# A change to a kernel

A Trainium2 kernel in Tile for eight cores. Each change is traced through the code before it is run; then its result is given, and at the end why.

## The inputs

From the reference program:

~~~python
D_MODEL = 1024
BATCH = 1
SEQ = 512
DEPTH = 1
ML_HEADS = 4
ML_HEAD_DIM = 128
ML_WIDTH = ML_HEADS * ML_HEAD_DIM
ML_CHUNK = 64
CONV_WIDTH = 4
AT_HEADS = 8
AT_HEAD_DIM = 64
AT_WIDTH = AT_HEADS * AT_HEAD_DIM
MIX_WIDTH = ML_WIDTH + AT_WIDTH
MOBA_BLOCK = 256
MOBA_TOPK = 3
MOBA_QCHUNK = 64
EPS = 1e-6
PROJ_SIZES = (2 * ML_WIDTH, ML_WIDTH, ML_WIDTH, ML_WIDTH, ML_HEADS, ML_HEADS, AT_WIDTH, AT_WIDTH, AT_WIDTH, AT_WIDTH)
PROJ_WIDTH = 4 * ML_WIDTH + ML_WIDTH + 2 * ML_HEADS + 4 * AT_WIDTH
kernel_name = 'hybrid_mlstm_moba_alibi'
_drawn_inputs = setup_float32
def setup_float32(seed: int = 0) -> dict:
    key = jax.random.key(0)
    ks = jax.random.split(key, 12)
    f32 = jnp.float32
    x = jax.random.normal(ks[0], (BATCH, SEQ, D_MODEL), f32)
    norm_w = 1.0 + 0.05 * jax.random.normal(ks[1], (DEPTH, D_MODEL), f32)
    w_in = jax.random.normal(ks[2], (DEPTH, D_MODEL, PROJ_WIDTH), f32) * D_MODEL ** -0.5
    b_igate = 0.1 * jax.random.normal(ks[3], (DEPTH, ML_HEADS), f32)
    b_fgate = jnp.linspace(3.0, 6.0, ML_HEADS, dtype=f32)[None, :] + 0.1 * jax.random.normal(ks[4], (DEPTH, ML_HEADS), f32)
    conv_w = jax.random.normal(ks[5], (DEPTH, CONV_WIDTH, 2 * ML_WIDTH), f32) * CONV_WIDTH ** -0.5
    conv_b = 0.02 * jax.random.normal(ks[6], (DEPTH, 2 * ML_WIDTH), f32)
    mlstm_norm_w = 1.0 + 0.05 * jax.random.normal(ks[7], (DEPTH, ML_WIDTH), f32)
    q_norm_w = 1.0 + 0.05 * jax.random.normal(ks[8], (DEPTH, AT_HEAD_DIM), f32)
    k_norm_w = 1.0 + 0.05 * jax.random.normal(ks[9], (DEPTH, AT_HEAD_DIM), f32)
    w_out = jax.random.normal(ks[10], (DEPTH, MIX_WIDTH, D_MODEL), f32) * MIX_WIDTH ** -0.5
    return {'x': x, 'norm_w': norm_w, 'w_in': w_in, 'b_igate': b_igate, 'b_fgate': b_fgate,
            'conv_w': conv_w, 'conv_b': conv_b, 'mlstm_norm_w': mlstm_norm_w,
            'q_norm_w': q_norm_w, 'k_norm_w': k_norm_w, 'w_out': w_out}
def setup_float32(seed=0):
    import zlib
    import numpy as np
    out = dict(_drawn_inputs(seed))
    spreads = {}
    factors = {'b_igate': 200.0, 'conv_b': 7.187, 'mlstm_norm_w': 3.007, 'q_norm_w': 8.0, 'k_norm_w': 8.0}
    for name, (base, spread) in spreads.items():
        noise = np.random.default_rng([zlib.crc32(name.encode()), seed]).standard_normal(out[name].shape)
        drawn = base * np.exp(spread * noise) if base else spread * noise
        out[name] = __import__('jax').numpy.asarray(drawn.astype(out[name].dtype))
    for name, factor in factors.items():
        out[name] = (out[name] * factor).astype(out[name].dtype)
    return out
def setup_inputs():
    return {k: jnp.asarray(v).astype(jnp.bfloat16) for k, v in setup_float32(0).items()}
~~~

## The kernel

This version passes the check below.

~~~python
import concourse.bass as bass
from concourse import mybir
BF = mybir.dt.bfloat16
F32 = mybir.dt.float32
OP = mybir.AluOpType
AF = mybir.ActivationFunctionType
ET = mybir.EngineType
NEG = -1e30
EPS = 1e-6
LNEXP = "natural_log_exp_and_others"
EXPTANH = "exp_and_others"
def input_shard_spec():
    return {"w_out": (None, None, ("core_a", "core_b", "hbm"))}
def _bc(col, n):
    return col.unsqueeze(2).broadcast_to([128, col.shape[1], n])
class _Arm:
    def __init__(self, tc, sb, ps, C, ins, pid, emit):
        self.tc, self.nc, self.sb, self.psp, self.C, self.ins, self.pid, self.emit = tc, tc.nc, sb, ps, C, ins, pid, emit
    def ps(self, shape, dt, name):
        return self.psp.tile(shape, dt, name=name, tag="b", bufs=6)
    def t(self, shape, dt, name):
        return self.sb.tile(shape, dt, name=name)
    def warm(self, n, w=512):
        for _ in range(n):
            self.nc.tensor.matmul(self.C["pw"][:, 0:w], self.C["ones"][:], self.C["wz"][:, 0:w], start=True, stop=True)
    def cols(self, rows, n, name):
        nc = self.nc
        pv = self.ps([128, n], BF, "p" + name)
        nc.tensor.transpose(pv[:], rows[0:n, :], self.C["ident"][0:n, 0:n])
        c = self.t([128, n], F32, name)
        nc.vector.tensor_copy(c[:], pv[:])
        return c
    def front(self):
        nc, C, xt = self.nc, self.C, self.C["xt"]
        xT = self.xT = self.t([128, 8, 512], BF, "xT")
        ss = self.ss = self.t([128, 4], F32, "ss")
        ja = self.t([128, 1024], BF, "ja")
        jd = self.t([128, 1024], BF, "jd")
        self.warm(5)
        nw = self.cols(C["rows"], 8, "nwc")
        def square(i, eng):
            if eng == 0:
                nc.scalar.activation(ja[:], xt[:, i, :], AF.Square, accum_out=ss[:, i:i + 1])
            else:
                nc.vector.tensor_tensor_reduce(jd[:], xt[:, i, :], xt[:, i, :], 1.0, 0.0, OP.mult, OP.add, ss[:, i:i + 1])
        square(0, 0)
        square(1, 1)
        for hf in range(2):
            pts = [self.ps([128, 4, 256], BF, f"pt{hf}{b}") for b in range(2)]
            for u in range(2):
                for k in range(8):
                    nc.tensor.transpose(pts[k % 2][:, k // 2, u * 128:(u + 1) * 128], xt[:, 2 * hf + u, k * 128:(k + 1) * 128], C["ident"][:])
            for k in range(8):
                dst, src = xT[:, k, hf * 256:(hf + 1) * 256], pts[k % 2][:, k // 2, :]
                if k % 2 == 0:
                    nc.scalar.mul(dst, src, nw[:, k:k + 1])
                else:
                    nc.vector.tensor_scalar_mul(dst, src, nw[:, k:k + 1])
        self.warm(6)
        square(2, 0)
        square(3, 1)
        L = self.t([128, 4], F32, "L")
        rs = self.rs = self.t([128, 4], F32, "rs")
        nc.scalar.activation(L[:], ss[:], AF.Ln, bias=C["eps"][:], scale=1.0 / 1024)
        nc.scalar.activation(rs[:], L[:], AF.Exp, scale=-0.5)
    def halve(self):
        hrs = self.t([128, 4], F32, "hrs")
        self.nc.gpsimd.tensor_scalar_mul(hrs[:], self.rs[:], 0.5)
        return hrs
    def arm(self, sb, pid):
        self.sb, self.pid = sb, pid
        return self
    def proj_cm(self, w, name, mid=None, at=1):
        p = self.ps([128, 512], F32, name)
        for k in range(8):
            self.nc.tensor.matmul(p[:], w[:, k, :], self.xT[:, k, :], start=(k == 0), stop=(k == 7))
            if mid and k == at:
                mid()
        return p
    def proj_tm(self, w, i, n, name):
        p = self.ps([128, n], F32, name)
        for k in range(8):
            self.nc.tensor.matmul(p[:], self.xT[:, k, i * 128:(i + 1) * 128], w[:, k, :], start=(k == 0), stop=(k == 7))
        return p
    def finish(self, y, i, scale, eng):
        nc = self.nc
        pt = self.ps([128, 128], BF, "pty")
        nc.tensor.transpose(pt[:], y, self.C["ident"][:])
        dst = self.C["send"][:, i, :]
        if eng == 0:
            nc.scalar.mul(dst, pt[:], scale)
        else:
            nc.vector.tensor_scalar_mul(dst, pt[:], scale)
        self.emit(i)
def _mlstm(A, load_wout):
    tc, nc, C, ins, pid = A.tc, A.nc, A.C, A.ins, A.pid
    w_in = ins["w_in"]
    def sect(off):
        return w_in[0, :, bass.ds(pid * 128 + off, 128)].rearrange("(k p) c -> p k c", p=128)
    wv = A.t([128, 8, 136], BF, "wv")
    wq = A.t([128, 8, 128], BF, "wq")
    wk = A.t([128, 8, 128], BF, "wk")
    woz = A.t([128, 8, 256], BF, "woz")
    cb = A.t([1, 2, 128], BF, "cb")
    gb = A.t([128, 8], BF, "gb")
    rows = A.t([16, 128], BF, "rowsm")
    nc.sync.dma_start(out=wv[:, :, 128:136], in_=w_in[0, :, 2560:2568].rearrange("(k p) c -> p k c", p=128))
    nc.sync.dma_start(out=wv[:, :, 0:128], in_=sect(1024))
    nc.sync.dma_start(out=gb[:, 0:4], in_=ins["b_igate"][0:1, :].broadcast_to([128, 4]))
    nc.sync.dma_start(out=gb[:, 4:8], in_=ins["b_fgate"][0:1, :].broadcast_to([128, 4]))
    nc.sync.dma_start(out=rows[0:4, :], in_=ins["conv_w"][0, :, bass.ds(pid * 128, 128)])
    nc.sync.dma_start(out=rows[4:8, :], in_=ins["conv_w"][0, :, bass.ds(pid * 128 + 512, 128)])
    nc.sync.dma_start(out=wq[:], in_=sect(0))
    nc.sync.dma_start(out=rows[8:9, :], in_=ins["mlstm_norm_w"][0:1, bass.ds(pid * 128, 128)])
    nc.sync.dma_start(out=cb[:], in_=ins["conv_b"][0:1, :].rearrange("o (h c) -> o h c", h=2)[:, :, bass.ds(pid * 128, 128)])
    nc.sync.dma_start(out=wk[:], in_=sect(512))
    nc.sync.dma_start(out=woz[:, :, 0:128], in_=sect(1536))
    nc.sync.dma_start(out=woz[:, :, 128:256], in_=sect(2048))
    load_wout()
    ident, ones, identF, onesF, trilF, zer = (C[n] for n in ("ident", "ones", "identF", "onesF", "trilF", "zer"))
    idb = identF[:].unsqueeze(1).broadcast_to([128, 4, 128])
    vb = A.t([128, 4, 129], BF, "vb")
    nc.gpsimd.memset(vb[:, :, 128:129], 1.0)
    xps = [A.t([128, 516], BF, f"xp{n}") for n in range(2)]
    for n in range(2):
        nc.gpsimd.memset(xps[n][:, 0:4], 0.0)
    rs = A.rs
    hrs = A.halve()
    wq4 = A.t([128, 1], F32, "wq4")
    dg = A.t([128, 8, 128], BF, "dg")
    g = A.t([128, 2, 4], F32, "g")
    gbd = gb[:].rearrange("p (a b) -> p a b", a=2)[:, :, bass.ds(pid, 1)].rearrange("p a b -> p (a b)")
    for i in range(4):
        pv = A.proj_tm(wv, i, 136, "pvt")
        if i == 0:
            dgR = A.t([128, 4, 128], F32, "dgR")
            nc.vector.tensor_mul(dgR[:], idb, _bc(rs[:], 128))
        gd = pv[:, 128:136].rearrange("p (a b) -> p a b", a=2)[:, :, bass.ds(pid, 1)].rearrange("p a b -> p (a b)")
        nc.vector.scalar_tensor_tensor(g[:, :, i], gd, rs[:, i:i + 1], gbd, OP.mult, OP.add)
        nc.scalar.mul(vb[:, i, 0:128], pv[:, 0:128], rs[:, i:i + 1])
        if i == 3:
            cols = A.cols(rows, 9, "mc")
            for n in range(8):
                nc.gpsimd.tensor_scalar_mul(dg[:, n, :], ident[:], cols[:, n:n + 1])
            nc.gpsimd.tensor_scalar_mul(wq4[:], cols[:, 8:9], 0.25)
    gi, gf = g[:, 0, :], g[:, 1, :]
    nf = A.t([128, 4], F32, "nf")
    nc.vector.scalar_tensor_tensor(nf[:], gf, -1.0, gf, OP.mult, OP.max)
    nc.scalar.activation(nf[:], nf[:], AF.Exp, scale=-1.0)
    nc.scalar.activation(nf[:], nf[:], AF.Ln, bias=1.0)
    lf = A.t([128, 4], F32, "lf")
    nc.vector.scalar_tensor_tensor(lf[:], gf, 0.0, nf[:], OP.min, OP.subtract)
    lc = A.t([128, 4], F32, "lc")
    nc.vector.tensor_tensor_scan(lc[:], lf[:], zer[:, 0:4], 0.0, OP.add, OP.add)
    pR = A.ps([128, 512], F32, "pR")
    nc.tensor.matmul(pR[:], onesF[:], dgR[:].rearrange("p a b -> p (a b)"), start=True, stop=True)
    rsb = A.t([128, 512], F32, "rsb")
    nc.scalar.copy(rsb[:], pR[:])
    nc.scalar.preload_act_table_set(EXPTANH)
    bc = A.t([128, 4], F32, "bc")
    ac = A.t([128, 4], F32, "ac")
    dgA = A.t([128, 4, 128], F32, "dgA")
    def cumsum():
        pb = A.ps([128, 4], F32, "pb")
        nc.tensor.matmul(pb[:], trilF[:], lf[:], start=True, stop=False)
        nc.tensor.matmul(pb[:], onesF[:], lc[:], start=False, stop=True)
        nc.vector.tensor_copy(bc[:], pb[:])
        nc.vector.tensor_sub(ac[:], gi, bc[:])
        nc.vector.tensor_mul(dgA[:], idb, _bc(ac[:], 128))
    pq = A.proj_cm(wq, "pq", mid=cumsum)
    nc.vector.tensor_mul(xps[0][:, 4:516], pq[:], rsb[:])
    pA = A.ps([128, 512], F32, "pA")
    nc.tensor.matmul(pA[:], onesF[:], dgA[:].rearrange("p a b -> p (a b)"), start=True, stop=True)
    M = A.t([128, 512], F32, "M")
    nc.vector.tensor_tensor_scan(M[:], pA[:], zer[:], 0.0, OP.max, OP.max)
    pk = A.proj_cm(wk, "pk")
    W = [A.t([128, 512 - 128 * j], F32, f"W{j}") for j in range(4)]
    def weights(j):
        nc.scalar.activation(W[j][:], M[:, 128 * j:512], AF.Exp, bias=ac[:, j:j + 1], scale=-1.0)
        nc.gpsimd.affine_select(W[j][:, 0:128], W[j][:, 0:128], pattern=[[1, 128]], compare_op=OP.is_ge, fill=0.0, base=0, channel_multiplier=-1)
    def conv(n):
        pc = A.ps([128, 512], F32, f"pc{n}")
        nc.tensor.matmul(pc[:], cb[:, n, :], C["orow"][:], start=True, stop=False)
        for t in range(4):
            nc.tensor.matmul(pc[:], dg[:, 4 * n + t, :], xps[n][:, 1 + t:513 + t], start=False, stop=(t == 3))
        e = A.t([128, 512], F32, f"e{n}")
        nc.scalar.activation(e[:], pc[:], AF.Tanh, scale=0.5)
        s = A.t([128, 512], BF, f"s{n}")
        nc.vector.scalar_tensor_tensor(s[:], e[:], 1.0, pc[:], OP.add, OP.mult)
        return s
    weights(0)
    nc.vector.tensor_mul(xps[1][:, 4:516], pk[:], rsb[:])
    E = A.t([128, 4], F32, "E")
    mj = A.t([128, 128], F32, "mj")
    for i in range(4):
        nc.vector.tensor_tensor_reduce(mj[:], M[:, i * 128:(i + 1) * 128], identF[:], 1.0, 0.0, OP.mult, OP.add, E[:, i:i + 1])
    nc.vector.tensor_add(E[:], E[:], bc[:])
    qT = conv(0)
    nc.scalar.activation(E[:], E[:], AF.Exp, scale=-1.0)
    nc.gpsimd.tensor_scalar_min(E[:], E[:], 1e18)
    weights(1)
    kT = conv(1)
    weights(2)
    weights(3)
    th = A.t([128, 4, 256], F32, "th")
    zs = A.t([128, 4, 128], F32, "zs")
    hs = A.t([128, 4, 128], F32, "hs")
    def gates(i):
        p = A.proj_tm(woz, i, 256, "poz")
        nc.scalar.activation(th[:, i, :], p[:], AF.Tanh, scale=hrs[:, i:i + 1])
        nc.vector.scalar_tensor_tensor(zs[:, i, :], th[:, i, 128:256], 1.0, p[:, 128:256], OP.add, OP.mult)
        nc.gpsimd.tensor_scalar_mul(zs[:, i, :], zs[:, i, :], rs[:, i:i + 1])
    gates(0)
    gates(1)
    gates(2)
    P = []
    def score(j):
        n = 512 - 128 * j
        pS = A.ps([128, 512], F32, f"pS{j}")
        nc.tensor.matmul(pS[:, 0:n], kT[:, 128 * j:128 * j + 128], qT[:, 128 * j:512], start=True, stop=True)
        pj = A.t([128, n], BF, f"P{j}")
        nc.vector.scalar_tensor_tensor(pj[:], pS[:, 0:n], 0.25 * 128 ** -0.5, W[j][:], OP.mult, OP.mult)
        P.append(pj)
    for j in range(4):
        score(j)
    gates(3)
    nc.scalar.preload_act_table_set(LNEXP)
    pns = [A.ps([128, 2, 129], F32, f"pn{h}") for h in range(2)]
    for i in range(4):
        for j in range(i + 1):
            nc.tensor.matmul(pns[i // 2][:, i % 2, :], P[j][:, 128 * (i - j):128 * (i - j) + 128], vb[:, j, :], start=(j == 0), stop=(j == i))
    A.warm(8)
    def head(h):
        d = A.t([128, 2, 2], F32, f"dn{h}")
        s = A.t([128, 2], F32, f"s2{h}")
        sl = slice(2 * h, 2 * h + 2)
        den = pns[h][:, :, 128:129].rearrange("p a b -> p (a b)")
        nc.vector.scalar_tensor_tensor(hs[:, sl, :], th[:, sl, 0:128], 1.0, pns[h][:, :, 0:128], OP.add, OP.mult)
        for u in range(2):
            sq = A.t([128, 128], F32, f"sq{h}{u}")
            nc.scalar.activation(sq[:], hs[:, 2 * h + u, :], AF.Square, scale=512 ** -0.5, accum_out=s[:, u:u + 1])
        nc.vector.scalar_tensor_tensor(d[:, 0, :], den, -1.0, E[:, sl], OP.mult, OP.max)
        nc.vector.tensor_max(d[:, 0, :], d[:, 0, :], den)
        nc.vector.scalar_tensor_tensor(d[:, 1, :], d[:, 0, :], EPS, d[:, 0, :], OP.mult, OP.mult)
        return d, s
    def scale(h, d, s):
        nc.vector.tensor_add(d[:, 1, :], d[:, 1, :], s[:])
        rr = A.t([128, 2], F32, f"r{h}")
        nc.scalar.activation(rr[:], d[:, 1, :], AF.Ln)
        nc.scalar.activation(rr[:], rr[:], AF.Exp, scale=-0.5)
        return rr
    def out(h, r):
        ys = []
        for u in range(2):
            i = 2 * h + u
            y = A.t([128, 128], BF, f"y{i}")
            nc.vector.scalar_tensor_tensor(y[:], hs[:, i, :], r[:, u:u + 1], zs[:, i, :], OP.mult, OP.mult)
            ys.append(y)
        return ys
    h0 = head(0)
    r0 = scale(0, *h0)
    h1 = head(1)
    r1 = scale(1, *h1)
    y01 = out(0, r0)
    y23 = out(1, r1)
    for i, y in enumerate(y01 + y23):
        A.finish(y[:], i, wq4[:], 1 - i % 2)
def _attn(A, load_wout):
    tc, nc, C, ins, pid = A.tc, A.nc, A.C, A.ins, A.pid
    w_in = ins["w_in"]
    def sect(off):
        return w_in[0, :, bass.ds(pid * 128 + (off - 512), 128)].rearrange("(k p) c -> p k c", p=128)
    wt = {n: A.t([128, 8, 128], BF, "aw" + n) for n in "qk"}
    wvz = A.t([128, 8, 256], BF, "awvz")
    rows = A.t([2, 128], BF, "rowsa")
    nc.sync.dma_start(out=wt["q"][:], in_=sect(2568))
    nc.sync.dma_start(out=wt["k"][:], in_=sect(3080))
    for u in range(2):
        nc.sync.dma_start(out=rows[0:1, u * 64:u * 64 + 64], in_=ins["q_norm_w"][0:1, :])
        nc.sync.dma_start(out=rows[1:2, u * 64:u * 64 + 64], in_=ins["k_norm_w"][0:1, :])
    nc.sync.dma_start(out=wvz[:, :, 0:128], in_=sect(3592))
    nc.sync.dma_start(out=wvz[:, :, 128:256], in_=sect(4104))
    load_wout()
    ident, ones = C["ident"], C["ones"]
    slope = A.t([128, 8], F32, "slope")
    for hd in range(8):
        nc.gpsimd.memset(slope[:, hd:hd + 1], 2.0 ** -(hd + 1))
    sl = slope[:, bass.ds(pid * 2 - 8, 2)]
    half = A.t([128, 2], F32, "half")
    nc.gpsimd.memset(half[:], 0.0)
    nc.gpsimd.memset(half[0:64, 0:1], 1.0)
    nc.gpsimd.memset(half[64:128, 1:2], 1.0)
    blk = A.t([128, 128], BF, "blk")
    nc.gpsimd.memset(blk[:], 0.0)
    nc.gpsimd.memset(blk[0:64, 0:64], 1.0 / 64)
    nc.gpsimd.memset(blk[64:128, 64:128], 1.0 / 64)
    va = A.t([128, 4, 2, 65], BF, "va")
    nc.gpsimd.memset(va[:, :, :, 64:65], 1.0)
    kr = A.t([128, 512], F32, "kr")
    nc.gpsimd.iota(kr[:], pattern=[[1, 512]], base=0, channel_multiplier=0, allow_small_or_imprecise_dtypes=True)
    kc = A.t([128, 4], F32, "kc")
    nc.gpsimd.iota(kc[:], pattern=[[128, 4]], base=0, channel_multiplier=1, allow_small_or_imprecise_dtypes=True)
    sls = A.t([128, 2], F32, "sls")
    nc.gpsimd.tensor_copy(sls[:], sl)
    al, bk = [], []
    for hd in range(2):
        a = A.t([128, 512], F32, f"al{hd}")
        nc.gpsimd.tensor_scalar_mul(a[:], kr[:], sls[:, hd:hd + 1])
        al.append(a)
        b = A.t([128, 4], F32, f"bk{hd}")
        nc.gpsimd.tensor_scalar_mul(b[:], kc[:], sls[:, hd:hd + 1])
        bk.append(b)
    rs = A.rs
    hrs = A.halve()
    em = A.t([128, 4], F32, "em")
    nc.vector.tensor_scalar(em[:], A.ss[:], EPS / 1024, EPS * EPS, OP.mult, OP.add)
    dE = A.t([128, 4, 128], BF, "dE")
    for i in range(4):
        nc.vector.tensor_scalar_mul(dE[:, i, :], ident[:], em[:, i:i + 1])
    qz = A.t([128, 2, 512], BF, "qz")
    kT = A.t([128, 512], BF, "kTa")
    zs = []
    def square(n, p):
        s = A.t([128, 512], BF, "sq" + n)
        nc.scalar.activation(s[:], p[:], AF.Square)
        return s
    def rnorm(n, s):
        pss = A.ps([128, 512], F32, "pss" + n)
        nc.tensor.matmul(pss[:], ones[:], dE[:].rearrange("p a b -> p (a b)"), start=True, stop=False)
        nc.tensor.matmul(pss[:], blk[:], s[:], start=False, stop=True)
        r = A.t([128, 512], F32, "r" + n)
        nc.scalar.activation(r[:], pss[:], AF.Ln)
        nc.scalar.activation(r[:], r[:], AF.Exp, scale=-0.5)
        return r
    def value(i):
        p = A.proj_tm(wvz, i, 256, "apv")
        nc.vector.tensor_scalar_mul(va[:, i, :, 0:64], p[:, 0:128].rearrange("p (a b) -> p a b", a=2), rs[:, i:i + 1])
        t = A.t([128, 128], F32, f"ath{i}")
        z = A.t([128, 128], F32, f"azs{i}")
        def gate():
            nc.scalar.activation(t[:], p[:, 128:256], AF.Tanh, scale=hrs[:, i:i + 1])
            nc.vector.scalar_tensor_tensor(z[:], t[:], 1.0, p[:, 128:256], OP.add, OP.mult)
            nc.gpsimd.tensor_scalar_mul(z[:], z[:], hrs[:, i:i + 1])
        zs.append(z)
        return gate
    pq = A.proj_cm(wt["q"], "apq")
    sq = square("q", pq)
    cols = A.cols(rows, 2, "ac2")
    wc = A.t([128, 1], F32, "wc")
    nc.gpsimd.tensor_scalar(wc[:], cols[:, 0:1], cols[:, 1:2], 0.125, OP.mult, OP.mult)
    nc.gpsimd.tensor_scalar_mul(half[:], half[:], wc[:])
    pk = A.proj_cm(wt["k"], "apk")
    sk = square("k", pk)
    mx = A.t([128, 2, 4], F32, "mx")
    dm = A.t([128, 2, 4, 128], BF, "dm")
    junk2 = A.t([128, 512], BF, "junk2")
    Ps = {}
    def rowmax(hd, i):
        n = 128 * (i + 1)
        pS = A.ps([128, 512], F32, "pSa")
        nc.tensor.matmul(pS[:, 0:n], qz[:, hd, 128 * i:n], kT[:, 0:n], start=True, stop=False)
        nc.tensor.matmul(pS[:, n - 128:n], ident[:], C["maskQ"][:], start=False, stop=True)
        nc.vector.tensor_tensor_reduce(junk2[:, 0:n], pS[:, 0:n], al[hd][:, 0:n], 1.0, -3e38, OP.add, OP.max, mx[:, hd, i:i + 1])
    def diag(hd):
        for i in range(4):
            nc.vector.tensor_scalar(dm[:, hd, i, :], ident[:], mx[:, hd, i:i + 1], -1.0, OP.mult, OP.mult)
    rq = rnorm("q", sq)
    g0 = value(0)
    for hd in range(2):
        nc.vector.scalar_tensor_tensor(qz[:, hd, :], pq[:], half[:, hd:hd + 1], rq[:], OP.mult, OP.mult)
    rk = rnorm("k", sk)
    nc.vector.tensor_mul(kT[:], pk[:], rk[:])
    nc.scalar.preload_act_table_set(EXPTANH)
    g1 = value(1)
    g0()
    rowmax(0, 0)
    rowmax(0, 1)
    g1()
    rowmax(0, 2)
    rowmax(0, 3)
    diag(0)
    value(2)()
    rowmax(1, 0)
    rowmax(1, 1)
    rowmax(1, 2)
    rowmax(1, 3)
    diag(1)
    def probs(hd, j):
        n = 512 - 128 * j
        pT = A.ps([128, 512], F32, "pTa")
        nc.tensor.matmul(pT[:, 0:n], kT[:, 128 * j:128 * j + 128], qz[:, hd, 128 * j:512], start=True, stop=False)
        nc.tensor.matmul(pT[:, 0:128], ident[:], C["maskT"][:], start=False, stop=False)
        nc.tensor.matmul(pT[:, 0:n], ones[:], dm[:, hd, j:4, :].rearrange("p a b -> p (a b)"), start=False, stop=True)
        pe = A.t([128, n], BF, f"pe{hd}{j}")
        nc.scalar.activation(pe[:], pT[:, 0:n], AF.Exp, bias=bk[hd][:, j:j + 1])
        Ps[hd, j] = pe
    def context(i):
        po = A.ps([128, 2, 65], F32, "apo")
        for hd in range(2):
            for j in range(i + 1):
                nc.tensor.matmul(po[:, hd, :], Ps[hd, j][:, 128 * (i - j):128 * (i - j) + 128], va[:, j, hd, :], start=(j == 0), stop=(j == i))
        rc = A.t([128, 2], F32, f"rc{i}")
        nc.vector.reciprocal(rc[:], po[:, :, 64:65].rearrange("p a b -> p (a b)"))
        y = A.t([128, 128], BF, f"ay{i}")
        for hd in range(2):
            nc.vector.scalar_tensor_tensor(y[:, hd * 64:hd * 64 + 64], po[:, hd, 0:64], rc[:, hd:hd + 1], zs[i][:, hd * 64:hd * 64 + 64], OP.mult, OP.mult)
        return y
    def leave(i, y):
        A.finish(y[:], i, 1.0, 1)
    probs(0, 0)
    probs(0, 1)
    value(3)()
    probs(0, 2)
    probs(0, 3)
    probs(1, 0)
    probs(1, 1)
    probs(1, 2)
    y0 = context(0)
    probs(1, 3)
    y1 = context(1)
    leave(0, y0)
    y2 = context(2)
    leave(1, y1)
    y3 = context(3)
    leave(2, y2)
    leave(3, y3)
    A.warm(6)
def kernel(tc, ins, outs):
    nc = tc.nc
    x, out = ins["x"], outs[0]
    grp = [list(range(8))]
    engines = {ET.PE, ET.Activation, ET.DVE, ET.Pool}
    with tc.sbuf_pool(name="main", bufs=1) as pool, tc.psum_pool(name="pf", bufs=1) as pfp, tc.psum_pool(name="pm", bufs=1) as pm:
        C = {}
        xt = C["xt"] = pool.tile([128, 4, 1024], BF, name="xt")
        for i in range(4):
            nc.sync.dma_start(out=xt[:, i, :], in_=x[0, i * 128:(i + 1) * 128, :])
        rows = C["rows"] = pool.tile([8, 128], BF, name="rows")
        nc.scalar.dma_start(out=rows[:], in_=ins["norm_w"][0, :].rearrange("(r c) -> r c", c=128))
        nc.scalar.preload_act_table_set(LNEXP)
        pid = nc.partition_id()
        send = C["send"] = pool.tile([128, 4, 128], BF, name="send")
        recv = pool.tile([128, 4, 8, 128], BF, name="recv")
        res = pool.tile([128, 4, 128], BF, name="res")
        full = pool.tile([128, 4, 8, 128], BF, name="full")
        wout = pool.tile([128, 8, 128], BF, name="wout")
        pf = [pfp.tile([128, 512], F32, name=f"pf{u}") for u in range(2)]
        C["pw"] = pf[0]
        def const(name, shape, dt):
            C[name] = pool.tile(shape, dt, name=name)
            return C[name]
        ones = const("ones", [128, 128], BF)
        nc.vector.memset(ones[:], 1.0)
        wz = const("wz", [128, 512], BF)
        nc.vector.memset(wz[:], 0.0)
        onesF = const("onesF", [128, 128], F32)
        nc.vector.memset(onesF[:], 1.0)
        identF = const("identF", [128, 128], F32)
        nc.gpsimd.affine_select(identF[:], onesF[:], pattern=[[1, 128]], compare_op=OP.is_equal, fill=0.0, base=0, channel_multiplier=-1)
        zer = const("zer", [128, 512], F32)
        nc.vector.memset(zer[:], 0.0)
        eps = const("eps", [128, 1], F32)
        nc.vector.memset(eps[:], EPS)
        ident = const("ident", [128, 128], BF)
        nc.vector.tensor_copy(ident[:], identF[:])
        orow = const("orow", [1, 512], BF)
        nc.vector.memset(orow[:], 1.0)
        trilF = const("trilF", [128, 128], F32)
        nc.gpsimd.affine_select(trilF[:], zer[:, 0:128], pattern=[[1, 128]], compare_op=OP.is_ge, fill=-1.0, base=0, channel_multiplier=-1)
        maskT = const("maskT", [128, 128], BF)
        nc.gpsimd.affine_select(maskT[:], zer[:, 0:128], pattern=[[1, 128]], compare_op=OP.is_ge, fill=NEG, base=0, channel_multiplier=-1)
        maskQ = const("maskQ", [128, 128], BF)
        nc.gpsimd.affine_select(maskQ[:], zer[:, 0:128], pattern=[[-1, 128]], compare_op=OP.is_ge, fill=NEG, base=0, channel_multiplier=1)
        def load_wout():
            nc.sync.dma_start(out=wout[:], in_=ins["w_out"][0, :, :].rearrange("(r p) c -> p r c", p=128))
        probe = pool.tile([128, 2, 8, 8], BF, name="probe")
        with tc.collective(replica_groups=grp, shared_outs=[recv[:], full[:], probe[:]], sems=10) as cc:
            def emit(i):
                cc.remote_dma_broadcast_einops(recv[:, i], send[:, i, :], remote_sem=cc.sems[i], repeat="R p c -> S p R c")
            def first(n):
                cc.remote_dma_broadcast_einops(probe[:, n], wz[:, 0:8], remote_sem=cc.sems[8 + n], repeat="R p c -> S p R c")
            with tc.manual_schedule(engines=engines):
                A = _Arm(tc, pool, pm, C, ins, pid, emit)
                A.front()
            with tc.If(pid < 4) as cmp:
                with tc.sbuf_pool(name="sm", bufs=1) as sb:
                    with tc.manual_schedule(engines=engines):
                        first(0)
                        _mlstm(A.arm(sb, nc.s_assert_within(pid, 0, 3)), load_wout)
            with cmp.Else():
                with tc.sbuf_pool(name="sa", bufs=1) as sb:
                    with tc.manual_schedule(engines=engines):
                        first(0)
                        _attn(A.arm(sb, nc.s_assert_within(pid, 4, 7)), load_wout)
            first(1)
            for i in range(4):
                cc.wait_inc(cc.sems[i], 16, acquire=[recv[:, i]])
            for i in range(4):
                p = pf[i % 2][:, (i // 2) * 128:(i // 2) * 128 + 128]
                for r in range(8):
                    nc.tensor.matmul(p, recv[:, i, r, :], wout[:, r, :], start=(r == 0), stop=(r == 7))
                nc.vector.tensor_add(res[:, i, :], p, xt[:, i, bass.ds(pid * 128, 128)])
                cc.remote_dma_broadcast_einops(full[:, i], res[:, i, :], remote_sem=cc.sems[4 + i], repeat="R p c -> S p R c")
            for i in range(4):
                cc.wait_inc(cc.sems[4 + i], 16, acquire=[full[:, i]])
                nc.sync.dma_start(out=out[0, i * 128:(i + 1) * 128, :], in_=full[:, i].rearrange("p r c -> p (r c)"))
            for n in range(2):
                cc.wait_inc(cc.sems[8 + n], 16, acquire=[probe[:, n]])
~~~

## The check

Each version is built for the chip and then run in the instruction-level simulator with its race detector on. The run must end, and the outputs must be finite and agree with the reference within bounds. A version can fail by a data race, a semaphore race, a deadlock, NaN or inf, wrong values, a read of memory that it has not written, or a refusal by the build. The simulator fills memory that was never written with NaN and refuses most reads of bytes that still belong to an earlier tile. Tile gives a tile its slot at its first write; tiles of one tag take their slots in the order in which the code first writes them, while other ready work may be reordered; a deadlock over slots is found when the kernel is built.

## Change 1, to the kernel above

~~~diff
--- before.py
+++ after.py
@@ -1,5 +1,6 @@
 import concourse.bass as bass
 from concourse import mybir
+from concourse.replica_groups import get_cc_xor_peer_info
 BF = mybir.dt.bfloat16
 F32 = mybir.dt.float32
 OP = mybir.AluOpType
@@ -10,12 +11,12 @@
 LNEXP = "natural_log_exp_and_others"
 EXPTANH = "exp_and_others"
 def input_shard_spec():
-    return {"w_out": (None, None, ("core_a", "core_b", "hbm"))}
+    return {}
 def _bc(col, n):
     return col.unsqueeze(2).broadcast_to([128, col.shape[1], n])
 class _Arm:
-    def __init__(self, tc, sb, ps, C, ins, pid, emit):
-        self.tc, self.nc, self.sb, self.psp, self.C, self.ins, self.pid, self.emit = tc, tc.nc, sb, ps, C, ins, pid, emit
+    def __init__(self, tc, sb, ps, C, ins, pid):
+        self.tc, self.nc, self.sb, self.psp, self.C, self.ins, self.pid = tc, tc.nc, sb, ps, C, ins, pid
     def ps(self, shape, dt, name):
         return self.psp.tile(shape, dt, name=name, tag="b", bufs=6)
     def t(self, shape, dt, name):
@@ -86,12 +87,12 @@
         nc = self.nc
         pt = self.ps([128, 128], BF, "pty")
         nc.tensor.transpose(pt[:], y, self.C["ident"][:])
-        dst = self.C["send"][:, i, :]
+        dst = self.C["send"][:, :, i, :]
+        src = pt[:].unsqueeze(1).broadcast_to([128, 2, 128])
         if eng == 0:
-            nc.scalar.mul(dst, pt[:], scale)
+            nc.scalar.mul(dst, src, scale)
         else:
-            nc.vector.tensor_scalar_mul(dst, pt[:], scale)
-        self.emit(i)
+            nc.vector.tensor_scalar_mul(dst, src, scale)
 def _mlstm(A, load_wout):
     tc, nc, C, ins, pid = A.tc, A.nc, A.C, A.ins, A.pid
     w_in = ins["w_in"]
@@ -116,7 +117,7 @@
     nc.sync.dma_start(out=wk[:], in_=sect(512))
     nc.sync.dma_start(out=woz[:, :, 0:128], in_=sect(1536))
     nc.sync.dma_start(out=woz[:, :, 128:256], in_=sect(2048))
-    load_wout()
+    load_wout(0, pid)
     ident, ones, identF, onesF, trilF, zer = (C[n] for n in ("ident", "ones", "identF", "onesF", "trilF", "zer"))
     idb = identF[:].unsqueeze(1).broadcast_to([128, 4, 128])
     vb = A.t([128, 4, 129], BF, "vb")
@@ -280,7 +281,7 @@
         nc.sync.dma_start(out=rows[1:2, u * 64:u * 64 + 64], in_=ins["k_norm_w"][0:1, :])
     nc.sync.dma_start(out=wvz[:, :, 0:128], in_=sect(3592))
     nc.sync.dma_start(out=wvz[:, :, 128:256], in_=sect(4104))
-    load_wout()
+    load_wout(1, pid - 4)
     ident, ones = C["ident"], C["ones"]
     slope = A.t([128, 8], F32, "slope")
     for hd in range(8):
@@ -439,11 +440,12 @@
         nc.scalar.dma_start(out=rows[:], in_=ins["norm_w"][0, :].rearrange("(r c) -> r c", c=128))
         nc.scalar.preload_act_table_set(LNEXP)
         pid = nc.partition_id()
-        send = C["send"] = pool.tile([128, 4, 128], BF, name="send")
-        recv = pool.tile([128, 4, 8, 128], BF, name="recv")
-        res = pool.tile([128, 4, 128], BF, name="res")
-        full = pool.tile([128, 4, 8, 128], BF, name="full")
-        wout = pool.tile([128, 8, 128], BF, name="wout")
+        send = C["send"] = pool.tile([128, 2, 4, 128], BF, name="send")
+        recv = pool.tile([128, 8, 128], BF, name="recv")
+        res = pool.tile([128, 2, 256], BF, name="res")
+        full = pool.tile([128, 2, 4, 2, 256], BF, name="full")
+        xres = pool.tile([128, 2, 256], BF, name="xres")
+        wout = pool.tile([128, 2, 8, 256], BF, name="wout")
         pf = [pfp.tile([128, 512], F32, name=f"pf{u}") for u in range(2)]
         C["pw"] = pf[0]
         def const(name, shape, dt):
@@ -471,38 +473,50 @@
         nc.gpsimd.affine_select(maskT[:], zer[:, 0:128], pattern=[[1, 128]], compare_op=OP.is_ge, fill=NEG, base=0, channel_multiplier=-1)
         maskQ = const("maskQ", [128, 128], BF)
         nc.gpsimd.affine_select(maskQ[:], zer[:, 0:128], pattern=[[-1, 128]], compare_op=OP.is_ge, fill=NEG, base=0, channel_multiplier=1)
-        def load_wout():
-            nc.sync.dma_start(out=wout[:], in_=ins["w_out"][0, :, :].rearrange("(r p) c -> p r c", p=128))
+        def load_wout(f, tile):
+            wv = ins["w_out"][0, :, :].rearrange("(r p) (h f c) -> f h p r c", p=128, h=2, f=2)
+            for h in range(2):
+                nc.sync.dma_start(out=wout[:, h], in_=wv[f, h])
+            xv = xt[:].rearrange("p t (h f c) -> f p t h c", h=2, f=2)
+            nc.gpsimd.tensor_copy(xres[:], xv[f][:, bass.ds(tile, 1), :, :].rearrange("p a h c -> p (a h) c"))
         probe = pool.tile([128, 2, 8, 8], BF, name="probe")
-        with tc.collective(replica_groups=grp, shared_outs=[recv[:], full[:], probe[:]], sems=10) as cc:
-            def emit(i):
-                cc.remote_dma_broadcast_einops(recv[:, i], send[:, i, :], remote_sem=cc.sems[i], repeat="R p c -> S p R c")
+        with tc.collective(replica_groups=grp, shared_outs=[recv[:], full[:], probe[:]], sems=5) as cc:
+            s_y, s_o, s_p = cc.sems[0], cc.sems[1:3], cc.sems[3:5]
             def first(n):
-                cc.remote_dma_broadcast_einops(probe[:, n], wz[:, 0:8], remote_sem=cc.sems[8 + n], repeat="R p c -> S p R c")
+                cc.remote_dma_broadcast_einops(probe[:, n], wz[:, 0:8], remote_sem=s_p[n], repeat="R p c -> S p R c")
             with tc.manual_schedule(engines=engines):
-                A = _Arm(tc, pool, pm, C, ins, pid, emit)
+                A = _Arm(tc, pool, pm, C, ins, pid)
                 A.front()
             with tc.If(pid < 4) as cmp:
                 with tc.sbuf_pool(name="sm", bufs=1) as sb:
                     with tc.manual_schedule(engines=engines):
-                        first(0)
                         _mlstm(A.arm(sb, nc.s_assert_within(pid, 0, 3)), load_wout)
             with cmp.Else():
                 with tc.sbuf_pool(name="sa", bufs=1) as sb:
                     with tc.manual_schedule(engines=engines):
-                        first(0)
                         _attn(A.arm(sb, nc.s_assert_within(pid, 4, 7)), load_wout)
-            first(1)
-            for i in range(4):
-                cc.wait_inc(cc.sems[i], 16, acquire=[recv[:, i]])
-            for i in range(4):
-                p = pf[i % 2][:, (i // 2) * 128:(i // 2) * 128 + 128]
-                for r in range(8):
-                    nc.tensor.matmul(p, recv[:, i, r, :], wout[:, r, :], start=(r == 0), stop=(r == 7))
-                nc.vector.tensor_add(res[:, i, :], p, xt[:, i, bass.ds(pid * 128, 128)])
-                cc.remote_dma_broadcast_einops(full[:, i], res[:, i, :], remote_sem=cc.sems[4 + i], repeat="R p c -> S p R c")
-            for i in range(4):
-                cc.wait_inc(cc.sems[4 + i], 16, acquire=[full[:, i]])
-                nc.sync.dma_start(out=out[0, i * 128:(i + 1) * 128, :], in_=full[:, i].rearrange("p r c -> p (r c)"))
-            for n in range(2):
-                cc.wait_inc(cc.sems[8 + n], 16, acquire=[probe[:, n]])
+            inc = cc.remote_dma_broadcast_einops(recv[:], send[:].rearrange("p b a c -> p (b a) c"), remote_sem=s_y, rearrange="R p S c -> S p R c")
+            cc.wait_inc(s_y, inc, acquire=[recv[:]])
+            with tc.manual_schedule(engines=engines):
+                for h in range(2):
+                    nc.tensor.matmul(pf[h][:, 0:256], ident[:], xres[:, h, :], start=True, stop=False)
+                for h in range(2):
+                    for r in range(8):
+                        nc.tensor.matmul(pf[h][:, 0:256], recv[:, r, :], wout[:, h, r, :], start=False, stop=(r == 7))
+                    if h == 0:
+                        nc.vector.tensor_copy(res[:, h, :], pf[h][:, 0:256])
+                    else:
+                        nc.scalar.copy(res[:, h, :], pf[h][:, 0:256])
+                    for arm in tc.SwitchCoreId([ET.Pool], n=128):
+                        rank = arm.logical % 8
+                        to = get_cc_xor_peer_info(arm.logical, rank)
+                        mask, n = 0, 0
+                        for b in range(16):
+                            if to.peer_dma_mask >> b & 1 and n < 8:
+                                mask, n = mask | 1 << b, n + 1
+                        assert n == 8
+                        cc.remote_dma(full[:, h, rank % 4, rank // 4, :], res[:, h, :], remote_sem=s_o[h], pid=to.peer_pid, routing_id=to.peer_routing_id, dma_engine_mask=mask)
+            ov = out[0, :, :].rearrange("(t p) (h c) -> h p t c", p=128, h=2)
+            for h in range(2):
+                cc.wait_inc(s_o[h], 64, acquire=[full[:, h]])
+                nc.sync.dma_start(out=ov[h], in_=full[:, h].rearrange("p t f c -> p t (f c)"))
~~~

### Trace

1. The diff, hunk by hunk.
   - Import of `get_cc_xor_peer_info`; `input_shard_spec` returns `{}`, so `w_out` is no longer split by column.
   - `_Arm` loses `emit`.
   - `finish` writes `send[:, :, i, :]`, two copies of the transposed tile.
   - `load_wout()` becomes `load_wout(0, pid)` or `load_wout(1, pid - 4)`.
   - `send` is [128,2,4,128], `recv` [128,8,128], `res` [128,2,256], `full` [128,2,4,2,256], `xres` [128,2,256] (new), `wout` [128,2,8,256].
   - `load_wout` issues two DMAs and one Pool copy into `xres`.
   - Semaphores go from 10 to 5: `s_y`, `s_o` (two), `s_p` (two). All calls of `first` and the waits on the probe are gone.
   - The tail: one exchange on `s_y`, matmuls in `pf[0]` and `pf[1]`, a `SwitchCoreId` on Pool with `cc.remote_dma` on `s_o[h]`, waits of 64, two output DMAs per core.

2. `finish`. `pt` is [128,128] in PSUM; `pt[:].unsqueeze(1).broadcast_to([128, 2, 128])` reads it twice with step 0. The destination `send[:, :, i, :]` has shape [128,2,128], outer step 512 elements. Both engines may read bf16 PSUM, and the output is in SBUF. For i=0..3 and b=0,1 all eight slots of `send` are written in either arm. The tag "b" use of `pt` is unchanged. Closed.

3. The weights. `"(r p) (h f c) -> f h p r c"` on 1024x1024 gives r=8, c=256, and `wv[f, h]` is [128,8,256], matching `wout[:, h]`. With the shard spec empty the 1024 columns are all present on each core. Columns for core (f, tile) are h*512 + f*256 + c. Row block r is mLSTM head r for r=0..3 and attention pair r-4 for r=4..7. Both h are written before `wout` is read. Closed.

4. `xres`. `xv[f]` is [128,4,2,256]; `bass.ds(tile, 1)` picks tile 0..3, since `pid` is asserted in 0..3 and `pid - 4` lands in 0..3. The flattening gives [128,2,256], equal to `xres[:]`. The engine is Pool, the operands are SBUF, which GpSimd can access. Who writes `xt`? The four DMAs at the head of the kernel, and Tile tracks that read. Both arms write `xres`, so every core has it before the tail. Closed.

5. The first exchange. The earlier calls used `"R p c -> S p R c"`, with R the source rank and S the receiver. Now `"R p S c -> S p R c"`: local input p S c = [128,8,128], local output p R c = [128,8,128]. Sender R's slot S is `send[:, S//4, S%4, :]`, which is token tile S%4. Receiver 6 therefore gets tile 2 from all eight, and its own `tile` is 6-4=2. Receiver 3 gets tile 3. The wait uses the returned `inc`, not a hand count, and every core both sends and waits. `send` is complete because the call follows the If. Closed, so far as the helper's count can be seen.

6. Does removing the probe remove a needed ordering? `probe` wrote only itself, and its two waits went with the two sends. `s_p` now has neither increments nor waits, so no wait there can hang. `probe` remains in `shared_outs` and no printed instruction reads it. Whether the collective itself accepts an unused shared tile is not printed.

7. The PSUM groups. `pf[0]` and `pf[1]` are [128,512] fp32, 2 KiB each, so one bank apiece. For h=0: `start=True` identity matmul, then r=0..7 with `start=False`, `stop` at r=7; likewise h=1 in the other bank. The Trainium skill's PSUM page says a `first_mm` clears written bits only in its own bank, so opening h=1 does not disturb h=0. The warm matmuls write `pf[0]` earlier in PE order, and the identity matmul's `start=True` clears what they left. `ident.T @ xres` adds the bf16 residual exactly. VectorE evacuates `pf[0]` and ScalarE `pf[1]`: separate banks. While VectorE reads `pf[0]`, PE writes `pf[1]`. No collision.

8. The space change per partition: `wout` +6144, `recv` -6144, `send` +1024, `xres` +1024, `res` and `full` 0. Net +2048 bytes; small, so no total is formed.

9. The second exchange, which is new in kind. Lines: `rank = arm.logical % 8`, `to = get_cc_xor_peer_info(arm.logical, rank)`, then one `cc.remote_dma(full[:, h, rank % 4, rank // 4, :], res[:, h, :], remote_sem=s_o[h], pid=to.peer_pid, ...)`. The loop runs over arms, and a core runs the one arm that is its own. So a core sends one DMA per h, to one `peer_pid`. By its name the helper gives the peer at `logical ^ rank`:
   - logical 0: 0^0 = 0.
   - logical 1: 1^1 = 0.
   - logical 5: 5^5 = 0.
   - logical 7: 7^7 = 0.
   - logical 13 on another chip: rank 5, 13^5 = 8, the first core of that group.

   All eight ranks thus address rank 0 of their group.

10. Values on rank 0. Sender rank 6 fills `full[:, h, 2, 1, :]`, which is tile 2, f=1; rank 0 fills `full[:, h, 0, 0, :]`. Eight disjoint pieces fill all of `full[:, h]`. `ov[h]` is p t c with c=512, and `p t (f c)` gives column h*512 + f*256 + c. The layout agrees with step 3, so rank 0's output would be right.

11. The count. `mask` keeps 8 bits, confirmed by `assert n == 8`. Taking one increment per engine, as the Trainium skill's DMA page describes for the engines that a DMA uses, rank 0 gets 8 senders × 8 = 64 on each `s_o[h]`, agreeing with `cc.wait_inc(s_o[h], 64, ...)`. The old constant of 16 belonged to a different call, a broadcast of eight senders, two each; the two constants do not conflict.

12. Who executes that wait? The closing loop `for h in range(2): cc.wait_inc(s_o[h], 64, acquire=[full[:, h]])` stands outside any If and any core switch, so ranks 1 to 7 execute it too. What raises `s_o[h]` on rank 3? The eight DMAs per h all go to rank 0, and no other printed line raises `s_o`. On rank 3 the value stays 0 and the wait is for 64.

13. Does another reading of the helper save it? If the second argument named the peer, each core would send to itself and collect 8, not 64. Any one-to-one pairing also gives 8 per core. For all eight cores to reach 64, 512 increments per h are needed; eight single-peer DMAs of eight engines make 64. Only a gather onto one core reaches the constant, and then seven cores starve. Could `remote_dma` fan out to all? It takes one `pid` and one `routing_id`, so nothing printed says so. The suspicion stands.

14. Remaining places. `res[:, h, :]` is written by VectorE or ScalarE before Pool sends it, a tracked dependency. The eight writes into rank 0's `full` are disjoint, so they do not race. `s_o[0]` and `s_o[1]` are separate, so one h cannot satisfy the other's wait.

15. Weighing. The layout, the residual, the PSUM groups and the first exchange hold together. The fault met first is the unconditional `cc.wait_inc(s_o[h], 64, ...)` on ranks 1 to 7, where no increment arrives on any schedule. A refusal by the collective builder is possible but rests on unseen code. The forecast is that the seven cores wait for ever at h=0 and the run does not end.

Verdict before the run: it deadlocks (chance of passing: 17 in 100).

### Result

The version deadlocked.

~~~text
concourse.bass_interp.DeadlockException: Deadlock detected!
 Core 6 deadlocked waiting for Sem102 (collective_1_88), sem=0 is_ge 64 in instruction I-2643
 Core 6 deadlocked waiting for Sem97 (barrier_Pool_Activation_PE_DVE_SP_release), sem=0 is_ge 1 in instruction I-2062
~~~

## Trying a fix

Steps 9 and 12 found it: core 6 reads `sem=0 is_ge 64` because all eight ranks address rank 0, and no sender reaches core 6. The Pool release barrier likely waits behind that. A repair must send each piece to all eight peers, giving 8 × 8 = 64 everywhere.

~~~diff
--- before.py
+++ after.py
@@ -510,11 +510,12 @@
                     for arm in tc.SwitchCoreId([ET.Pool], n=128):
                         rank = arm.logical % 8
-                        to = get_cc_xor_peer_info(arm.logical, rank)
-                        mask, n = 0, 0
-                        for b in range(16):
-                            if to.peer_dma_mask >> b & 1 and n < 8:
-                                mask, n = mask | 1 << b, n + 1
-                        assert n == 8
-                        cc.remote_dma(full[:, h, rank % 4, rank // 4, :], res[:, h, :], remote_sem=s_o[h], pid=to.peer_pid, routing_id=to.peer_routing_id, dma_engine_mask=mask)
+                        for d in range(8):
+                            to = get_cc_xor_peer_info(arm.logical, d)
+                            mask, n = 0, 0
+                            for b in range(16):
+                                if to.peer_dma_mask >> b & 1 and n < 8:
+                                    mask, n = mask | 1 << b, n + 1
+                            assert n == 8
+                            cc.remote_dma(full[:, h, rank % 4, rank // 4, :], res[:, h, :], remote_sem=s_o[h], pid=to.peer_pid, routing_id=to.peer_routing_id, dma_engine_mask=mask)
             ov = out[0, :, :].rearrange("(t p) (h c) -> h p t c", p=128, h=2)
             for h in range(2):
~~~

With `d` from 0 to 7, `logical ^ d` visits every core of the group, so each receiver gets eight disjoint pieces per h and 64 increments on `s_o[h]`. The slot depends only on the sender's rank, so the layout holds. The new risks are the unseen helper, a send to the core itself, and an increment per DMA other than 8. These leave a good but not certain chance. Chance of passing: 76 in 100.

The patched version passed the check.

The pass confirms that eight sends per h, of eight engines each, bring 64 to every core; the patched version was not run on a chip. It does not show that the helper computes `logical ^ d`, since a plain peer index would visit the same eight. The messages show that no increment reached core 6; that all eight ranks addressed rank 0 is read from the helper's name and is not printed. The patch cures the fault. "must send each piece to all eight peers" holds only if every core is to store the whole output.

## Why change 1 failed

`cc.wait_inc` by default only declares that a semaphore will gain a count. What waits is a later access to `full[:, h]`, here the output `nc.sync.dma_start`, and the end of the kernel, which waits for every announced count. Before the change one broadcast per piece reached every receiver, which kept count and arrivals equal on each core.

A chip would likely hang too (not run): no printed instruction raises that semaphore on core 6.

The trace in hindsight. The forecast was right, and steps 9 to 12 decided it. Step 12 is loose with "execute that wait", and step 15 with calling the `cc.wait_inc` the fault met first: it executes nothing by default. Step 5's "the wait uses the returned `inc`" likewise names a declaration; the matmuls reading `recv` are what wait. Step 13's other reading, in which each core sends to itself, would have left 8 on core 6, and the message shows 0. Steps 9 and 11 rested on the unseen helper and on one increment per engine; the patched version's pass, with 64 declared on every core, supports the second. It also settles step 6's doubt about the unused `probe` for this check.

To carry over. When a broadcast to all cores becomes a point-to-point `cc.remote_dma`, work out the targets of every rank, and let no core declare a larger count than the increments that arrive there.
